# A change to a kernel

A Trainium2 kernel in Tile. Each change is traced through the code before it is run; then its result is given, and at the end why.

## The inputs

From the reference program:

~~~python
D_MODEL = 1024
BATCH = 1
SEQ = 256
DEPTH = 1
BRANCH_W = D_MODEL // 2
POOL_WINDOWS = (2, 4, 8, 16)
N_POOL_GROUPS = len(POOL_WINDOWS)
POOL_GROUP_W = BRANCH_W // N_POOL_GROUPS
DILATED_GROUPS = ((128, 1), (512, 4), (2048, 16))
N_ATT_GROUPS = len(DILATED_GROUPS)
HEAD_DIM = 64
HEADS_PER_GROUP = BRANCH_W // HEAD_DIM
N_ATT_HEADS = N_ATT_GROUPS * HEADS_PER_GROUP
QKV_W = N_ATT_HEADS * HEAD_DIM
Q_BLOCK = 128
NUM_BUCKETS = 32
MAX_DISTANCE = 1024
IN_W = 2 * BRANCH_W + 3 * QKV_W + BRANCH_W + 2 * D_MODEL
RMS_EPS = 1e-6
NEG_INF = -1e30
DEPTH_2 = 2
N_MIXERS = 2
N_CONV_LAYERS = (DEPTH_2 + N_MIXERS - 1) // N_MIXERS
N_ATTN_LAYERS = DEPTH_2 // N_MIXERS
CONV_WIDTH = 3
N_HEADS = 16
N_KV_HEADS = 4
HEAD_DIM_2 = D_MODEL // N_HEADS
GROUP = N_HEADS // N_KV_HEADS
WINDOW = 128
BLOCK = 128
NEG_INF_2 = -1e30
N_BUCKETS = 32
MAX_DISTANCE_2 = 128
PEER_HEADS = 8
N_KEYS = 128
N_EXPERTS = N_KEYS * N_KEYS
PEER_TOPK = 16
QUERY_DIM = 256
SUB_DIM = QUERY_DIM // 2
def setup_inputs(seed=0):
    out = dict(first_inputs(seed))
    for name, value in second_inputs(seed + 1).items():
        if name != "x":
            out[name + "_2"] = value
    return out
def setup_inputs(seed=0):
    import zlib
    import numpy as np
    out = dict(_drawn_inputs(seed))
    spreads = {}
    factors = {'b_gate': 8.0,
     'attn_norm_g_2': 8.0,
     'attn_sink_2': 8.0,
     'rel_bias_2': 8.0,
     'ffn_norm_g_2': 8.0,
     'peer_w_q_2': 3.716,
     'peer_subkeys_2': 3.732,
     'peer_u_2': 4.127,
     'peer_v_2': 3.7,
     'final_norm_g_2': 2.873}
    for name, (base, spread) in spreads.items():
        noise = np.random.default_rng([zlib.crc32(name.encode()), seed]).standard_normal(out[name].shape)
        drawn = base * np.exp(spread * noise) if base else spread * noise
        out[name] = __import__('jax').numpy.asarray(drawn.astype(out[name].dtype))
    for name, factor in factors.items():
        out[name] = (out[name] * factor).astype(out[name].dtype)
    return out
~~~

## The kernel

This version passes the check below. Parts that the changes do not touch are left out, as marked.

~~~python
from contextlib import ExitStack
import numpy as np
import concourse.bass as bass
import concourse.tile as tile
from concourse import mybir
from concourse._compat import with_exitstack
from concourse.masks import make_identity
F32 = mybir.dt.float32
F32R = mybir.dt.float32r
BF16 = mybir.dt.bfloat16
U32 = mybir.dt.uint32
AF = mybir.ActivationFunctionType
OP = mybir.AluOpType
AX = mybir.AxisListType
PSUM = bass.MemoryType.PSUM
T, D, P = 256, 1024, 128
# ... lines 17 to 25 stand in the diff
]
@with_exitstack
def two_blocks(ctx: ExitStack, tc: tile.TileContext, io, out):
    nc = tc.nc
    V, S, G, PE, SY = nc.vector, nc.scalar, nc.gpsimd, nc.tensor, nc.sync
    const = ctx.enter_context(tc.tile_pool(name="const", bufs=1))
    stream = ctx.enter_context(tc.tile_pool(name="stream", bufs=1))
    small = ctx.enter_context(tc.tile_pool(name="small", bufs=2))
    p_mm = ctx.enter_context(tc.tile_pool(name="p_mm", bufs=2, space=PSUM))
    p_tr = ctx.enter_context(tc.tile_pool(name="p_tr", bufs=2, space=PSUM))
    p_acc = ctx.enter_context(tc.tile_pool(name="p_acc", bufs=4, space=PSUM))
    def bank(which, name):
        return which.tile([P, 512], F32, tag="b", name=name)
# ... lines 39 to 45 stand in the diff
    G.iota(iota_f, pattern=[[1, P]], base=0, channel_multiplier=0,
           allow_small_or_imprecise_dtypes=True)
# ... lines 48 to 69 stand in the diff
        S.copy(out=hi, in_=raw)
        on_pool = pool_share and count[0] % pool_share == 0
        (G if on_pool else V).tensor_tensor(out=lo, in0=raw, in1=hi.bitcast(F32), op=OP.subtract)
        return hi, lo
    def products(ps, pairs, first, last):
        n = len(pairs)
        for i, ((ah, al), (bh, bl)) in enumerate(pairs):
            PE.matmul(out=ps, lhsT=ah, rhs=bh, start=first and i == 0, stop=False)
            PE.matmul(out=ps, lhsT=ah, rhs=bl, start=False, stop=False)
            PE.matmul(out=ps, lhsT=al, rhs=bh, start=False, stop=last and i == n - 1)
    def dense_t(src, acts, pool_share=0):
        ah, al = acts
        hi, lo = split(fetch(src), pool_share)
        ps = bank(p_mm, "mm")[:, :T]
# ... lines 84 to 126 stand in the diff
        hi = pool.tile([P, n], F32R, tag=tag + "h", name=tag + "h", bufs=bufs)
        lo = pool.tile([P, n], F32R, tag=tag + "l", name=tag + "l", bufs=bufs)
        S.copy(out=hi, in_=src)
        V.tensor_tensor(out=lo, in0=src, in1=hi.bitcast(F32), op=OP.subtract)
        return hi, lo
    def transpose_p(pool, pieces, name):
        t = pool.tile([P, len(pieces) * P], F32, tag=name, name=name)
        for i in range(0, len(pieces), 4):
            n = min(4, len(pieces) - i)
            ps = bank(p_acc, "tr")
            for m in range(n):
                PE.transpose(ps[:, m * P:(m + 1) * P], pieces[i + m], ident)
            dst = t[:, i * P:(i + n) * P]
            if (i // 4) % 2 == 0:
                S.copy(out=dst, in_=ps[:, :n * P])
            else:
# ... lines 143 to 152 stand in the diff
            pool_scale = b1.tile([P, 4], F32, name="pool_scale")
            SY.dma_start(out=pool_scale, in_=io["pool_scale"])
# ... lines 155 to 173 stand in the diff
                    for kk in range(2):
                        k = 2 * c + kk
                        s = slice(kk * 512, (kk + 1) * 512)
                        for a in range(2):
                            products(acc[a], [((acts[0][:, k, a * P:(a + 1) * P],
                                                acts[1][:, k, a * P:(a + 1) * P]),
# ... lines 180 to 241 stand in the diff
                w = 1
                nxt = w2.tile([P, n], F32, tag="win", name="win")
                V.tensor_tensor(out=nxt[:, 1:n], in0=cur[:, 1:n], in1=cur[:, 0:n - 1], op=OP.add)
                cur, lo, hi = nxt, 1, n
                while w < half:
                    nxt = w2.tile([P, n], F32, tag="win", name="win")
# ... lines 248 to 254 stand in the diff
                PE.matmul(out=ps, lhsT=w_pool[:, g], rhs=pooled, start=True, stop=True)
                y = w2.tile([P, T], F32, tag="y", name="y")
# ... lines 257 to 300 stand in the diff
                S.copy(out=gb, in_=dense_t(io["conv_w_in"][n], acts))
                gc = w2.tile([P, T], F32, tag="gc", name="gc")
                S.copy(out=gc, in_=dense_t(io["conv_w_in"][8 + n], acts))
                pr = w2.tile([P, T + 2], F32, tag="pr", name="pr")
                V.memset(pr[:, 0:1], 0.0)
                V.memset(pr[:, T + 1:T + 2], 0.0)
                V.tensor_tensor(out=pr[:, 1:T + 1], in0=dense_t(io["conv_w_in"][16 + n], acts),
                                in1=gc, op=OP.mult)
                y = w2.tile([P, T], F32, tag="y", name="y")
                V.tensor_scalar(y, pr[:, 0:T], taps[:, 0, n:n + 1], None, op0=OP.mult)
                for w in (1, 2):
                    V.scalar_tensor_tensor(out=y, in0=pr[:, w:w + T], scalar=taps[:, w, n:n + 1],
                                           in1=y, op0=OP.mult, op1=OP.add)
# ... lines 314 to 324 stand in the diff
            bias = b1.tile([P, 16, 384], F32, name="bias2")
# ... lines 326 to 332 stand in the diff
            for n in range(2):
                S.copy(out=k_t[:, n], in_=dense_t(io["attn_w_qk"][8 + n], acts))
            acc = [bank(p_acc, "acc")[:, :256] for _ in range(2)]
            for c in range(2):
                hi, lo = split(fetch(io["attn_w_v"][c]))
                for kk in range(4):
                    k = 4 * c + kk
                    s = slice(kk * 256, (kk + 1) * 256)
                    for a in range(2):
                        products(acc[a], [((acts[0][:, k, a * P:(a + 1) * P],
                                            acts[1][:, k, a * P:(a + 1) * P]),
# ... lines 344 to 396 stand in the diff
                two = es1.enter_context(tc.tile_pool(name="two", bufs=2))
                sv = [one.tile([P, 16, 16], F32, name=f"sv{a}") for a in range(2)]
                si = [one.tile([P, 16, 16], U32, name=f"si{a}") for a in range(2)]
                for n in range(16):
# ... lines 401 to 407 stand in the diff
                    for a in range(2):
                        PE.matmul(out=sc[:, a * P:(a + 1) * P], lhsT=q[:, a * P:(a + 1) * P],
                                  rhs=sk[:, n % 2], start=True, stop=True)
                    for a in range(2):
                        s = sc[:, a * P:(a + 1) * P]
                        rest = two.tile([P, P], F32, tag="rest", name="rest")
                        V.max(out=sv[a][:, n, 0:8], in_=s)
                        V.max_index(out=si[a][:, n, 0:8], in_max=sv[a][:, n, 0:8], in_values=s)
                        V.match_replace(out=rest, in_to_replace=sv[a][:, n, 0:8], in_values=s,
                                        imm_value=LOWEST)
                        V.max(out=sv[a][:, n, 8:16], in_=rest)
                        V.max_index(out=si[a][:, n, 8:16], in_max=sv[a][:, n, 8:16], in_values=rest)
                ij = one.tile([P, 2, T], BF16, name="ij")
                gt = [one.tile([P, T], BF16, name=f"gt{i}") for i in range(3)]
                state = {}
                def candidates(a, part):
                    c = one.tile([P, 4, 112], F32, tag="cand", name="cand")
                    v4 = sv[a].rearrange("q (h p) k -> q h p k", p=2)[:, 4 * part:4 * part + 4]
                    for a0, na, nb, c0 in ((0, 4, 16, 0), (4, 12, 4, 64)):
                        V.tensor_tensor(
                            out=c[:, :, c0:c0 + na * nb].rearrange("q h (a b) -> q h a b", b=nb),
                            in0=v4[:, :, 0, a0:a0 + na].unsqueeze(3).to_broadcast([P, 4, na, nb]),
                            in1=v4[:, :, 1, 0:nb].unsqueeze(2).to_broadcast([P, 4, na, nb]),
                            op=OP.add)
# ... lines 432 to 436 left out
                def best(a, h):
                    c, tv, pos = state["c"][:, h % 4], state["tv"][:, h], state["pos"][:, h]
                    rest = two.tile([P, 112], F32, tag="rest", name="rest")
# ... lines 440 to 504 left out
                def scatter(tg, done):
# ... lines 506 to 519 left out
                    dst = X[:, tg].rearrange("p i t -> p t i")
# ... lines 521 to 526 left out
                for a in range(2):
                    for part in range(2):
                        jobs.append(lambda a=a, part=part: candidates(a, part))
                        jobs += [lambda a=a, h=h: best(a, h) for h in range(4 * part, 4 * part + 4)]
                    jobs.append(lambda a=a: (ranks(a), weights(a)))
                    jobs += [lambda a=a, s=s, p=p: keys(a, s, p) for s in range(2) for p in range(2)]
                    jobs.append(lambda a=a: turn(a))
                J1 = 40
                at = {}
                for i, job in enumerate(jobs):
                    at.setdefault(i * J1 // len(jobs), []).append(job)
                for tg in range(64):
                    at.setdefault(J1 + tg * (P - J1) // 64, []).append(tg)
                ready = 0
                for i in range(P):
                    for job in at.get(i, []):
# ... lines 543 to 547 left out
                    ps = dense_t(io["peer_u"][l, i], acts, 4).rearrange("p (g t) -> p g t", t=4)
                    if ready:
                        h = two.tile([P, 64, 4], F32, tag="h", name="h")
                        S.activation(out=h[:, :ready], in_=ps[:, :ready], func=AF.Gelu)
                        V.tensor_tensor(out=X[:, :ready, i], in0=X[:, :ready, i], in1=h[:, :ready],
                                        op=OP.mult)
                    if ready < 64:
# ... lines 555 to 561 stand in the diff
                    lo = va.tile([P, T], F32R, tag="al", name="al")
                    S.copy(out=hi.rearrange("p (g t) -> p g t", t=4), in_=src)
# ... lines 564 to 582 stand in the diff
    gqa_mixer()
    peer(1)
    finish()
def _bucket(rel, n_buckets, max_distance):
    f = np.float32
    half = n_buckets // 2
    exact = half // 2
    n = np.abs(rel)
    nf = np.maximum(n, 1).astype(f)
    large = exact + (np.log(nf / f(exact)) / f(np.log(max_distance / exact))
                     * f(half - exact)).astype(np.int32)
    large = np.minimum(large, half - 1)
    return np.where(rel > 0, half, 0) + np.where(n < exact, n, large)
def _layout(a):
    f = np.float32
    def cols(w, n0, n1):
        return w[:, n0:n1].reshape(-1, P, (n1 - n0) // P, P).transpose(2, 1, 0, 3).reshape(
            (n1 - n0) // P, P, -1)
# ... lines 601 to 607 stand in the diff
    o["b_gate"] = per_partition(a["b_gate"][0].reshape(-1))
    rel = (np.arange(384) - P)[None, :] - np.arange(P)[:, None]
    bias = np.empty((P, 8, 3, 384), f)
    for g, (n_side, dil) in enumerate(((64, 1), (64, 4), (64, 16))):
        ok = (rel % dil == 0) & (np.abs(rel) <= n_side * dil)
        t = a["rel_bias"][_bucket(rel, 32, 1024)][:, :, 8 * g:8 * g + 8].transpose(0, 2, 1)
        bias[:, :, g] = np.where(ok[:, None, :], t, f(NEG))
    o["bias_1"] = bias
    t = a["rel_bias_2"][_bucket(rel, 32, 128)].transpose(0, 2, 1)
    o["bias_2"] = np.where((np.abs(rel) <= 128)[:, None, :], t, f(NEG))
    o["w_pool"] = a["w_pool"][0].transpose(1, 0, 2)
    o["pool_scale"] = per_partition(a["pool_scale"][0])
    pos = np.arange(T)
    inv = []
    for win in (2, 4, 8, 16):
# ... lines 623 to 645 stand in the diff
    o["peer_v"] = a["peer_v_2"]
    o["final_g"] = a["final_norm_g_2"]
    return {n: np.ascontiguousarray(o[n]) for n in NAMES}
def kernel(**inputs):
    import concourse.bacc as _bacc
    from concourse.bass_utils import run_bass_kernel_spmd as _run
    laid = _layout({n: np.asarray(v) for n, v in inputs.items()})
    nc = _bacc.Bacc("TRN2", target_bir_lowering=False, num_devices=1,
                    dynamic_dma_scratch_size=1024)
    io, arrays = {}, {}
    for n, v in laid.items():
        arrays[f"in_{n}_dram"] = v
        io[n] = nc.dram_tensor(f"in_{n}_dram", v.shape, mybir.dt.from_np(v.dtype),
                               kind="ExternalInput").ap()
    out = nc.dram_tensor("out_0_dram", (1, T, D), F32, kind="ExternalOutput").ap()
    with tile.TileContext(nc) as tc:
        two_blocks(tc, io, out)
    r = _run(nc, [arrays], core_ids=[0])
    return r.results[0]["out_0_dram"]
~~~

## The check

Each version is built for the chip and then run in the instruction-level simulator with its race detector on. The run must end, and the outputs must be finite and agree with the reference within bounds. A version can fail by a data race, a semaphore race, a deadlock, NaN or inf, wrong values, a read of memory that it has not written, or a refusal by the build. The simulator fills memory that was never written with NaN and refuses most reads of bytes that still belong to an earlier tile. Tile gives a tile its slot at its first write; tiles of one tag take their slots in the order in which the code first writes them, while other ready work may be reordered; a deadlock over slots is found when the kernel is built. The race detector takes semaphore waits and drains, with what follows from them, as order. Queue order serves between TensorE's matmuls and transposes, except in the row-tile case below; on another engine it does not order a compute instruction's write after an earlier compute instruction's read, whatever the distance. It also counts as data races, when nothing orders them, two engines on one PSUM bank and 32-partition quadrant, reads included; two matmuls from different row tiles of one tiling mode into one bank and quadrant; and two Pool instructions in which different Q7 cores both read or both write the same 16 partitions, the cores being counted from each operand's start partition. A wait on an engine's compute instruction covers its earlier compute instructions. Most reads of SBUF or PSUM bytes last written under another tensor's name are refused, padding included.

## Change 1, to the kernel above

~~~diff
--- before.py
+++ after.py
@@ -17,9 +17,10 @@
 EPS = 1e-6
 NEG = -1e30
 LOWEST = -3.0e38
+AHEAD = 200
 NAMES = [
     "x", "norm_gain", "w_qk", "w_v", "w_rest", "b_gate", "bias_1", "w_pool", "pool_scale",
-    "inv_count", "w_proj_a", "w_proj_b", "w_out", "final_gain",
+    "inv_count", "w_proj", "w_out", "final_gain",
     "conv_g", "conv_w_in", "conv_w", "conv_w_out",
     "attn_g", "attn_w_qk", "attn_w_v", "attn_sink", "attn_w_o", "bias_2",
     "ffn_g", "peer_w_q", "peer_subkeys", "peer_u", "peer_v", "final_g",
@@ -39,7 +40,9 @@
     ident = const.tile([P, P], F32, name="ident")
     make_identity(nc, ident)
     x = const.tile([P, 2, D], F32, name="x")
-    SY.dma_start(out=x, in_=io["x"].rearrange("(a p) d -> p a d", p=P))
+    sums = [const.tile([P, 2], F32, name=f"ss{a}") for a in range(2)]
+    for a in range(2):
+        (SY, S)[a].dma_start(out=x[:, a], in_=io["x"][a * P:(a + 1) * P])
     xh = const.tile([P, 8, T], F32R, name="xh")
     xl = const.tile([P, 8, T], F32R, name="xl")
     iota_f = const.tile([P, P], BF16, name="iota_f")
@@ -48,22 +51,15 @@
     iota_4 = const.tile([P, P, 4], BF16, name="iota_4")
     G.iota(iota_4, pattern=[[1, P], [0, 4]], base=0, channel_multiplier=0,
            allow_small_or_imprecise_dtypes=True)
-    eps = const.tile([P, 1], F32, name="eps")
-    V.memset(eps, EPS)
-    def param(name, shape):
-        t = const.tile(shape, F32, name="c_" + name)
-        SY.dma_start(out=t, in_=io[name])
-        return t
-    norm_gain = param("norm_gain", [P, 8])
-    conv_g = param("conv_g", [P, 8])
-    attn_g = param("attn_g", [P, 8])
-    ffn_g = param("ffn_g", [P, 2, 8])
     count = [0]
     def fetch(src):
         raw = stream.tile([P, D], F32, tag="raw", name="raw", bufs=4)
         SY.dma_start(out=raw, in_=src)
         return raw
     def split(raw, pool_share=0):
+        with tc.high_priority(offset=AHEAD):
+            return split_now(raw, pool_share)
+    def split_now(raw, pool_share):
         count[0] += 1
         hi = stream.tile([P, D], F32R, tag="hi", name="hi", bufs=2)
         lo = stream.tile([P, D], F32R, tag="lo", name="lo", bufs=2)
@@ -84,43 +80,75 @@
         products(ps, [((hi[:, k * P:(k + 1) * P], lo[:, k * P:(k + 1) * P]), (ah[:, k], al[:, k]))
                       for k in range(8)], True, True)
         return ps
-    def rows_into(acc, act, wt, first, last):
-        (ah, al), (hi, lo) = act, wt
-        for a in range(2):
-            for w, (l, r) in enumerate(((ah, hi), (ah, lo), (al, hi))):
-                for half in range(2):
-                    PE.matmul(out=acc[a][half], lhsT=l[:, a * P:(a + 1) * P],
-                              rhs=r[:, half * 512:(half + 1) * 512],
-                              start=first and w == 0, stop=last and w == 2)
+    def rows_into(acc, n, tile_of, skew=2):
+        late = []
+        def row(i, a, act, wt):
+            (ah, al), (hi, lo) = act, wt
+            s = slice(a * P, (a + 1) * P)
+            for half in range(2):
+                d = slice(half * 512, (half + 1) * 512)
+                for w, (l, r) in enumerate(((ah, hi), (ah, lo), (al, hi))):
+                    PE.matmul(out=acc[a][half], lhsT=l[:, s], rhs=r[:, d],
+                              start=i == 0 and w == 0, stop=i == n - 1 and w == 2)
+        for i in range(n):
+            act, wt = tile_of(i)
+            row(i, 0, act, wt)
+            if i < n - skew:
+                row(i, 1, act, wt)
+            else:
+                late.append((i, act, wt))
+        for i, act, wt in late:
+            row(i, 1, act, wt)
     def accumulators():
         return [[bank(p_acc, "acc") for _ in range(2)] for _ in range(2)]
+    def sum_squares(a, half):
+        k = 4 * a + 2 * half
+        S.activation(out=xl[:, k:k + 2].rearrange("p k t -> p (k t)"),
+                     in_=x[:, a, half * 512:(half + 1) * 512], func=AF.Square,
+                     accum_out=sums[a][:, half:half + 1])
     def add_to_x(acc):
         for a in range(2):
             for half in range(2):
                 s = slice(half * 512, (half + 1) * 512)
                 V.tensor_tensor(out=x[:, a, s], in0=acc[a][half], in1=x[:, a, s], op=OP.add)
-    def inverse_rms(a, scratch):
-        ss = small.tile([P, 1], F32, tag="ss", name="ss")
-        S.activation(out=scratch, in_=x[:, a], func=AF.Square, accum_out=ss)
+                sum_squares(a, half)
+    def inverse_rms(a):
+        ss = sums[a]
+        m = small.tile([P, 1], F32, tag="ms", name="ms")
+        V.tensor_tensor(out=m, in0=ss[:, 0:1], in1=ss[:, 1:2], op=OP.add)
+        V.tensor_scalar(m, m, 1.0 / D, EPS, op0=OP.mult, op1=OP.add)
+        i = small.tile([P, 1], U32, tag="ri", name="ri")
+        V.tensor_scalar(i, m.bitcast(U32), 1, None, op0=OP.logical_shift_right)
         r = small.tile([P, 1], F32, tag="r", name="r")
-        S.activation(out=r, in_=ss, func=AF.Sqrt, bias=eps, scale=1.0 / D)
-        V.reciprocal(out=r, in_=r)
+        V.tensor_scalar(r.bitcast(U32), i, -1.0, float(0x5F3759DF), op0=OP.mult, op1=OP.add)
+        V.tensor_scalar(m, m, -0.5, None, op0=OP.mult)
+        t = small.tile([P, 1], F32, tag="rt", name="rt")
+        for _ in range(3):
+            V.tensor_tensor(out=t, in0=r, in1=r, op=OP.mult)
+            V.tensor_tensor(out=t, in0=t, in1=m, op=OP.mult)
+            V.scalar_tensor_tensor(out=r, in0=t, scalar=1.5, in1=r, op0=OP.add, op1=OP.mult)
         return r
-    def norm_t(gain):
+    def spread(pool, src, tag="spread"):
+        t = pool.tile([P, D], F32, tag=tag, name="spread", bufs=None if tag == "p_t" else 1)
+        SY.dma_start(out=t, in_=src.partition_broadcast(P))
+        return t
+    def norm_t(gain_src):
         with tc.tile_pool(name="nrm", bufs=2) as nrm:
-            xs = []
+            gain = spread(nrm, gain_src)
             for a in range(2):
                 xn = nrm.tile([P, D], F32, tag="xn", name="xn")
-                r = inverse_rms(a, xn)
-                V.tensor_scalar(xn, x[:, a], r, None, op0=OP.mult)
-                xs.append(xn)
-            for k in range(8):
-                ps = bank(p_acc, "tr")[:, :T]
-                for a in range(2):
-                    PE.transpose(ps[:, a * P:(a + 1) * P], xs[a][:, k * P:(k + 1) * P], ident)
-                S.activation(out=xh[:, k], in_=ps, func=AF.Copy, scale=gain[:, k:k + 1])
-                V.scalar_tensor_tensor(out=xl[:, k], in0=ps, scalar=gain[:, k:k + 1],
-                                       in1=xh[:, k].bitcast(F32), op0=OP.mult, op1=OP.subtract)
+                V.scalar_tensor_tensor(out=xn, in0=x[:, a], scalar=inverse_rms(a), in1=gain,
+                                       op0=OP.mult, op1=OP.mult)
+                for q in range(2):
+                    ps = bank(p_mm if a else p_tr, "tr")
+                    for k in range(4):
+                        c = (4 * q + k) * P
+                        PE.transpose(ps[:, k * P:(k + 1) * P], xn[:, c:c + P], ident)
+                    ps = ps.rearrange("p (k t) -> p k t", k=4)
+                    hi = xh[:, 4 * q:4 * q + 4, a * P:(a + 1) * P]
+                    lo = xl[:, 4 * q:4 * q + 4, a * P:(a + 1) * P]
+                    S.copy(out=hi, in_=ps)
+                    V.tensor_tensor(out=lo, in0=ps, in1=hi.bitcast(F32), op=OP.subtract)
         return xh, xl
     def split_act(pool, src, tag, bufs=1):
         n = src.shape[-1]
@@ -143,10 +171,10 @@
                 V.tensor_copy(out=dst, in_=ps[:, :n * P])
         return t
     def first_block():
+        acts = norm_t(io["norm_gain"])
         with ExitStack() as es:
             b1 = es.enter_context(tc.tile_pool(name="b1", bufs=1))
             w2 = es.enter_context(tc.tile_pool(name="w2", bufs=2))
-            acts = norm_t(norm_gain)
             bias = b1.tile([P, 8, 3, 384], F32, name="bias")
             w_pool = b1.tile([P, 4, P], F32, name="w_pool")
             SY.dma_start(out=w_pool, in_=io["w_pool"])
@@ -155,19 +183,15 @@
             b_gate = b1.tile([P, 16], F32, name="b_gate")
             SY.dma_start(out=b_gate, in_=io["b_gate"])
             inv_count = b1.tile([P, 4, T], F32, name="inv_count")
-            q_t = b1.tile([P, 12, T], F32, name="q_t")
-            k_t = b1.tile([P, 12, T], F32, name="k_t")
+            q_t = [b1.tile([P, 3, T], F32, name=f"q_t{i}") for i in range(4)]
+            k_t = [b1.tile([P, 3, T], F32, name=f"k_t{i}") for i in range(4)]
             v_n = b1.tile([P, 2, 3, 512], F32, name="v_n")
-            for n in range(12):
-                ps = dense_t(io["w_qk"][n], acts)
-                S.activation(out=q_t[:, n], in_=ps, func=AF.Copy, scale=0.125)
-                if n == 0:
-                    SY.dma_start(out=bias, in_=io["bias_1"])
-                    SY.dma_start(out=inv_count, in_=io["inv_count"].partition_broadcast(P))
-            for n in range(12):
-                ps = dense_t(io["w_qk"][12 + n], acts)
-                S.copy(out=k_t[:, n], in_=ps)
-            for g in range(3):
+            rz = b1.tile([P, 2, 8], F32, name="rz")
+            u = b1.tile([P, 4, T + 16], F32, name="u")
+            V.memset(u, 0.0)
+            gate_a = b1.tile([P, 4, T], F32, name="gate_a")
+            gate_b = b1.tile([P, 4, T], F32, name="gate_b")
+            def values(g):
                 acc = [bank(p_acc, "acc") for _ in range(2)]
                 for c in range(4):
                     hi, lo = split(fetch(io["w_v"][g, c]))
@@ -180,62 +204,70 @@
                                                (hi[:, s], lo[:, s]))], k == 0, k == 7)
                 for a in range(2):
                     S.copy(out=v_n[:, a, g], in_=acc[a])
-            att = b1.tile([P, 4, T], F32, name="att")
+            def qk(hp, g):
+                n = g * 4 + hp
+                S.activation(out=q_t[hp][:, g], in_=dense_t(io["w_qk"][n], acts), func=AF.Copy,
+                             scale=0.125)
+                S.copy(out=k_t[hp][:, g], in_=dense_t(io["w_qk"][12 + n], acts))
+            def rest(n):
+                ps = dense_t(io["w_rest"][n], acts)
+                dst = u[:, n, 8:8 + T] if n < 4 else (gate_a, gate_b)[n // 4 - 1][:, n % 4]
+                S.copy(out=dst, in_=ps)
             def attend(h):
                 o = 64 * (h % 2)
                 pr = []
                 for a in range(2):
-                    s = w2.tile([P, 3, T], F32, tag="s", name="s")
-                    for lo_g, hi_g in ((0, 2), (2, 3)):
+                    s = w2.tile([P, 3, T], F32, tag="s", name="s", bufs=4)
+                    m = small.tile([P, 2], F32, tag="m", name="m")
+                    for i, (lo_g, hi_g) in enumerate(((0, 2), (2, 3))):
                         ng = hi_g - lo_g
                         ps = bank(p_acc, "sc")[:, :ng * T].rearrange("p (g t) -> p g t", g=ng)
                         for g in range(lo_g, hi_g):
-                            n = g * 4 + h // 2
-                            PE.matmul(out=ps[:, g - lo_g], lhsT=q_t[o:o + 64, n, a * P:(a + 1) * P],
-                                      rhs=k_t[o:o + 64, n], start=True, stop=True)
-                        V.tensor_tensor(out=s[:, lo_g:hi_g], in0=ps,
-                                        in1=bias[:, h, lo_g:hi_g, P - a * P:P - a * P + T], op=OP.add)
+                            PE.matmul(out=ps[:, g - lo_g], lhsT=q_t[h // 2][o:o + 64, g, a * P:(a + 1) * P],
+                                      rhs=k_t[h // 2][o:o + 64, g], start=True, stop=True)
+                        V.tensor_tensor_reduce(
+                            out=s[:, lo_g:hi_g], in0=ps,
+                            in1=bias[:, h, lo_g:hi_g, P - a * P:P - a * P + T], op0=OP.add,
+                            op1=OP.max, scale=1.0, scalar=m[:, 0:1] if i else LOWEST,
+                            accum_out=m[:, i:i + 1])
+                    V.tensor_scalar(m[:, 0:1], m[:, 1:2], -1.0, None, op0=OP.mult)
                     s2 = s.rearrange("p g t -> p (g t)")
-                    m = small.tile([P, 1], F32, tag="m", name="m")
-                    V.tensor_reduce(out=m, in_=s2, axis=AX.X, op=OP.max, negate=True)
-                    z = small.tile([P, 1], F32, tag="z", name="z")
-                    S.activation(out=s2, in_=s2, func=AF.Exp, bias=m, accum_out=z)
-                    V.reciprocal(out=z, in_=z)
-                    V.tensor_scalar(s2, s2, z, None, op0=OP.mult)
+                    S.activation(out=s2, in_=s2, func=AF.Exp, bias=m[:, 0:1],
+                                 accum_out=rz[:, a, h:h + 1])
                     pr.append(s)
-                p_t = transpose_p(w2, [pr[a][:, g, c * P:(c + 1) * P]
-                                       for g in range(3) for c in range(2) for a in range(2)], "p_t")
-                return p_t
-            def weighted(h, p_t, ps):
-                o = 64 * (h % 2)
-                for i in range(6):
-                    PE.matmul(out=ps[o:o + 64, :T], lhsT=v_n[:, i % 2, i // 2, h * 64:(h + 1) * 64],
-                              rhs=p_t[:, i * T:(i + 1) * T], start=i == 0, stop=i == 5)
-            for hp in range(4):
-                ps = bank(p_tr, "pv")
-                for h in (2 * hp, 2 * hp + 1):
-                    weighted(h, attend(h), ps)
-                S.copy(out=att[:, hp], in_=ps[:, :T])
-            u = b1.tile([P, 4, T + 16], F32, name="u")
-            V.memset(u, 0.0)
-            gate_a = b1.tile([P, 4, T], F32, name="gate_a")
-            gate_b = b1.tile([P, 4, T], F32, name="gate_b")
-            gates = b1.tile([P, 16, T], F32, name="gates")
-            for n in range(28):
-                ps = dense_t(io["w_rest"][n], acts)
-                if n < 4:
-                    S.copy(out=u[:, n, 8:8 + T], in_=ps)
-                elif n < 8:
-                    S.copy(out=gate_a[:, n - 4], in_=ps)
-                elif n < 12:
-                    S.copy(out=gate_b[:, n - 8], in_=ps)
-                else:
-                    S.activation(out=gates[:, n - 12], in_=ps, func=AF.Identity,
-                                 bias=b_gate[:, n - 12:n - 11])
+                return transpose_p(w2, [pr[a][:, g, c * P:(c + 1) * P]
+                                        for g in range(3) for c in range(2) for a in range(2)], "p_t")
+            def weighted(h, p_t, pv):
+                for a in range(2):
+                    for i in range(6):
+                        PE.matmul(out=pv[a][:, h * 64:(h + 1) * 64],
+                                  lhsT=p_t[:, i * T + a * P:i * T + (a + 1) * P],
+                                  rhs=v_n[:, i % 2, i // 2, h * 64:(h + 1) * 64],
+                                  start=i == 0, stop=i == 5)
+            ya, yb = [], []
+            for g in range(3):
+                qk(0, g)
+            SY.dma_start(out=bias, in_=io["bias_1"])
+            SY.dma_start(out=inv_count, in_=io["inv_count"].partition_broadcast(P))
+            for g in range(3):
+                values(g)
+            todo = [lambda hp=hp, g=g: qk(hp, g) for hp in range(1, 4) for g in range(3)]
+            todo += [lambda n=n: rest(n) for n in range(12)]
+            pv = [bank(p_tr, "pv") for _ in range(2)]
+            for h in range(8):
+                weighted(h, attend(h), pv)
+                for _ in range(min(len(todo), 2 if h < 6 and h % 2 == 0 else 1 if h < 6 else 5)):
+                    todo.pop(0)()
+            while todo:
+                todo.pop(0)()
+            att = b1.tile([P, 2, 8, 64], F32, name="att")
+            for a in range(2):
+                V.reciprocal(out=rz[:, a], in_=rz[:, a])
+                V.tensor_tensor(out=att[:, a], in0=pv[a].rearrange("p (h d) -> p h d", h=8),
+                                in1=rz[:, a].unsqueeze(2).to_broadcast([P, 8, 64]), op=OP.mult)
             S.activation(out=gate_a, in_=gate_a, func=AF.Silu)
             S.activation(out=gate_b, in_=gate_b, func=AF.Silu)
-            ya = []
-            for g in range(4):
+            def pool_branch(g):
                 half = 1 << g
                 n = T + 16
                 cur = u[:, g]
@@ -248,7 +280,7 @@
                     V.tensor_tensor(out=nxt[:, lo + w:hi - w], in0=cur[:, lo:hi - 2 * w],
                                     in1=cur[:, lo + 2 * w:hi], op=OP.add)
                     cur, lo, hi, w = nxt, lo + w, hi - w, 2 * w
-                pooled = w2.tile([P, T], F32, tag="pooled", name="pooled")
+                pooled = w2.tile([P, T], F32, tag="mg", name="pooled")
                 V.tensor_tensor(out=pooled, in0=cur[:, 8:8 + T], in1=inv_count[:, g], op=OP.mult)
                 V.tensor_tensor(out=pooled, in0=pooled, in1=u[:, g, 8:8 + T], op=OP.subtract)
                 ps = bank(p_tr, "mix")[:, :T]
@@ -257,44 +289,65 @@
                 V.scalar_tensor_tensor(out=y, in0=ps, scalar=pool_scale[:, g:g + 1], in1=gate_a[:, g],
                                        op0=OP.mult, op1=OP.mult)
                 ya.append(split_act(b1, y, f"ya{g}"))
-            yb = []
+            def att_branch(m):
+                y = w2.tile([P, T], F32, tag="y", name="y")
+                ps = bank(p_tr, "at")[:, :T]
+                for a in range(2):
+                    PE.transpose(ps[:, a * P:(a + 1) * P],
+                                 att[:, a, 2 * m:2 * m + 2].rearrange("p h d -> p (h d)"), ident)
+                V.tensor_tensor(out=y, in0=ps, in1=gate_b[:, m], op=OP.mult)
+                yb.append(split_act(b1, y, f"yb{m}"))
+            gates = {}
+            def gate(n, i):
+                c = 8 * i + n
+                gt = w2.tile([P, T], F32, tag=f"gt{i}", name=f"gt{i}")
+                S.activation(out=gt, in_=dense_t(io["w_rest"][12 + c], acts), func=AF.Sigmoid,
+                             bias=b_gate[:, c:c + 1])
+                gates[n, i] = gt
+            def merge(n):
+                hi, lo = split(fetch(io["w_proj"][n]))
+                parts = []
+                for i, act in enumerate((ya, yb)):
+                    y = w2.tile([P, T], F32, tag=("y", "mg")[i], name="y")
+                    ps = bank(p_tr, "pj")[:, :T]
+                    products(ps, [((hi[:, c:c + P], lo[:, c:c + P]), act[k])
+                                  for k, c in enumerate(range(512 * i, 512 * i + 512, P))], True, True)
+                    V.tensor_tensor(out=y, in0=ps, in1=gates[n, i], op=OP.mult)
+                    parts.append(y)
+                V.tensor_tensor(out=parts[0], in0=parts[0], in1=parts[1], op=OP.add)
+                return split_act(b1, parts[0], f"mt{n}")
+            gate(0, 0)
+            gate(0, 1)
+            for g in range(4):
+                pool_branch(g)
+            gate(1, 0)
+            gate(1, 1)
             for m in range(4):
-                y = w2.tile([P, T], F32, tag="y", name="y")
-                V.tensor_tensor(out=y, in0=att[:, m], in1=gate_b[:, m], op=OP.mult)
-                yb.append(split_act(b1, y, f"yb{m}"))
-            S.activation(out=gates, in_=gates, func=AF.Sigmoid)
+                att_branch(m)
+            merged = [merge(0)]
+            def merged_rows(n):
+                if n < 6:
+                    gate(n + 2, 0)
+                    gate(n + 2, 1)
+                if n < 7:
+                    merged.append(merge(n + 1))
+                return merged[n], split(fetch(io["w_out"][n * P:(n + 1) * P]))
             acc = accumulators()
-            for c in range(4):
-                wa = split(fetch(io["w_proj_a"][c]))
-                wb = split(fetch(io["w_proj_b"][c]))
-                for nn in range(2):
-                    n = 2 * c + nn
-                    y = w2.tile([P, T], F32, tag="y", name="y")
-                    mg = w2.tile([P, T], F32, tag="mg", name="mg")
-                    for i, (wt, act) in enumerate(((wa, ya), (wb, yb))):
-                        ps = bank(p_mm, "mm")[:, :T]
-                        products(ps, [((wt[0][:, nn * 512 + k * P:nn * 512 + (k + 1) * P],
-                                        wt[1][:, nn * 512 + k * P:nn * 512 + (k + 1) * P]), act[k])
-                                      for k in range(4)], True, True)
-                        V.tensor_tensor(out=(y, mg)[i], in0=ps, in1=gates[:, 8 * i + n], op=OP.mult)
-                    V.tensor_tensor(out=mg, in0=mg, in1=y, op=OP.add)
-                    act = split_act(w2, mg, "mt", bufs=2)
-                    rows_into(acc, act, split(fetch(io["w_out"][n * P:(n + 1) * P])), n == 0, n == 7)
+            rows_into(acc, 8, merged_rows)
             add_to_x(acc)
-            gain = w2.tile([P, D], F32, tag="p_t", name="gain")
-            SY.dma_start(out=gain, in_=io["final_gain"].partition_broadcast(P))
+            gain = spread(w2, io["final_gain"], "p_t")
             for a in range(2):
-                scratch = w2.tile([P, D], F32, tag="p_t", name="sq")
-                r = inverse_rms(a, scratch)
-                V.scalar_tensor_tensor(out=x[:, a], in0=x[:, a], scalar=r, in1=gain,
+                V.scalar_tensor_tensor(out=x[:, a], in0=x[:, a], scalar=inverse_rms(a), in1=gain,
                                        op0=OP.mult, op1=OP.mult)
+                for half in range(2):
+                    sum_squares(a, half)
     def conv_mixer():
+        acts = norm_t(io["conv_g"])
         with ExitStack() as es:
             cv = es.enter_context(tc.tile_pool(name="cv", bufs=1))
             w2 = es.enter_context(tc.tile_pool(name="cw", bufs=3))
             taps = cv.tile([P, 3, 8], F32, name="taps")
             SY.dma_start(out=taps, in_=io["conv_w"])
-            acts = norm_t(conv_g)
             outs = []
             for n in range(8):
                 gb = w2.tile([P, T], F32, tag="gb", name="gb")
@@ -314,11 +367,10 @@
                 V.tensor_tensor(out=y, in0=y, in1=gb, op=OP.mult)
                 outs.append(split_act(cv, y, f"o{n}"))
             acc = accumulators()
-            for n in range(8):
-                rows_into(acc, outs[n], split(fetch(io["conv_w_out"][n * P:(n + 1) * P])),
-                          n == 0, n == 7)
+            rows_into(acc, 8, lambda n: (outs[n], split(fetch(io["conv_w_out"][n * P:(n + 1) * P]))))
             add_to_x(acc)
     def gqa_mixer():
+        acts = norm_t(io["attn_g"])
         with ExitStack() as es:
             b1 = es.enter_context(tc.tile_pool(name="ga", bufs=1))
             w2 = es.enter_context(tc.tile_pool(name="gw", bufs=2))
@@ -326,7 +378,6 @@
             SY.dma_start(out=bias, in_=io["bias_2"])
             sink = b1.tile([P, 16], F32, name="sink")
             SY.dma_start(out=sink, in_=io["attn_sink"].partition_broadcast(P))
-            acts = norm_t(attn_g)
             k_t = b1.tile([P, 2, T], F32, name="k2_t")
             q_t = b1.tile([P, 8, T], F32, name="q2_t")
             v_n = b1.tile([P, 2, 256], F32, name="v2_n")
@@ -344,53 +395,93 @@
                                            (hi[:, s], lo[:, s]))], k == 0, k == 7)
             for a in range(2):
                 S.copy(out=v_n[:, a], in_=acc[a])
-            outs = []
+            nm = b1.tile([P, 2, 16], F32, name="nm")
+            z = b1.tile([P, 2, 16], F32, name="z")
+            zs = b1.tile([P, 2, 16], F32, name="zs")
+            zh = b1.tile([P, 8, T], F32R, name="zh")
+            zl = b1.tile([P, 8, T], F32R, name="zl")
+            def pair(n, a, pv):
+                m, g = n // 4, n % 4
+                pr = w2.tile([P, 2, T], F32, tag="s2", name="s2", bufs=4)
+                ps = [bank(p_acc, "sc")[:, :T] for _ in range(2)]
+                for e in range(2):
+                    o = 64 * e
+                    PE.matmul(out=ps[e], lhsT=q_t[o:o + 64, n, a * P:(a + 1) * P],
+                              rhs=k_t[o:o + 64, m], start=True, stop=True)
+                for e in range(2):
+                    h = 4 * (2 * m + e) + g
+                    V.tensor_tensor_reduce(
+                        out=pr[:, e], in0=ps[e], in1=bias[:, h, P - a * P:P - a * P + T],
+                        op0=OP.add, op1=OP.max, scale=1.0, scalar=sink[:, h:h + 1],
+                        accum_out=nm[:, a, h:h + 1])
+                h0 = 8 * m + g
+                both = nm[:, a, h0:h0 + 5:4]
+                V.tensor_scalar(both, both, -1.0, None, op0=OP.mult)
+                for e in range(2):
+                    h = h0 + 4 * e
+                    S.activation(out=pr[:, e], in_=pr[:, e], func=AF.Exp, bias=nm[:, a, h:h + 1],
+                                 accum_out=z[:, a, h:h + 1])
+                p_t = transpose_p(w2, [pr[:, e, c * P:(c + 1) * P]
+                                       for e in range(2) for c in range(2)], "p2_t")
+                for e in range(2):
+                    h, kv = h0 + 4 * e, 2 * m + e
+                    for c in range(2):
+                        PE.matmul(out=pv[m][:, (h % 8) * 64:(h % 8 + 1) * 64],
+                                  lhsT=p_t[:, (2 * e + c) * P:(2 * e + c + 1) * P],
+                                  rhs=v_n[:, c, kv * 64:(kv + 1) * 64],
+                                  start=c == 0, stop=c == 1)
+            def heads_out(a, pv):
+                V.tensor_tensor(out=zs[:, a], in0=nm[:, a], in1=sink, op=OP.add)
+                S.activation(out=zs[:, a], in_=zs[:, a], func=AF.Exp)
+                V.tensor_tensor(out=z[:, a], in0=z[:, a], in1=zs[:, a], op=OP.add)
+                V.reciprocal(out=z[:, a], in_=z[:, a])
+                for m in range(2):
+                    att = w2.tile([P, 8, 64], F32, tag="att", name="att")
+                    V.tensor_tensor(out=att, in0=pv[m].rearrange("p (h d) -> p h d", h=8),
+                                    in1=z[:, a, 8 * m:8 * m + 8].unsqueeze(2).to_broadcast([P, 8, 64]),
+                                    op=OP.mult)
+                    att = att.rearrange("p h d -> p (h d)")
+                    ps = bank(p_acc, "tr")
+                    for i in range(4):
+                        PE.transpose(ps[:, i * P:(i + 1) * P], att[:, i * P:(i + 1) * P], ident)
+                    ps = ps.rearrange("p (k t) -> p k t", k=4)
+                    hi = zh[:, 4 * m:4 * m + 4, a * P:(a + 1) * P]
+                    S.copy(out=hi, in_=ps)
+                    V.tensor_tensor(out=zl[:, 4 * m:4 * m + 4, a * P:(a + 1) * P], in0=ps,
+                                    in1=hi.bitcast(F32), op=OP.subtract)
+            acc = [None, None]
+            w_o = []
+            def row(n, a):
+                hi, lo = w_o[n]
+                s = slice(a * P, (a + 1) * P)
+                for half in range(2):
+                    d = slice(half * 512, (half + 1) * 512)
+                    for w, (p, r) in enumerate(((zh, hi), (zh, lo), (zl, hi))):
+                        PE.matmul(out=acc[a][half], lhsT=p[:, n, s], rhs=r[:, d],
+                                  start=n == 0 and w == 0, stop=n == 7 and w == 2)
+            pv = [bank(p_tr, "pv") for _ in range(2)]
             for n in range(8):
                 S.activation(out=q_t[:, n], in_=dense_t(io["attn_w_qk"][n], acts), func=AF.Copy,
                              scale=0.125)
-                kv, g = n // 4, n % 4
-                pv = bank(p_tr, "pv")
-                for e in range(2):
-                    o = 64 * e
-                    h = (2 * kv + e) * 4 + g
-                    pr = w2.tile([P, 2, T], F32, tag="s2", name="s2")
-                    ps = bank(p_acc, "sc").rearrange("p (a t) -> p a t", a=2)
-                    for a in range(2):
-                        PE.matmul(out=ps[:, a], lhsT=q_t[o:o + 64, n, a * P:(a + 1) * P],
-                                  rhs=k_t[o:o + 64, kv], start=True, stop=True)
-                        V.tensor_tensor(out=pr[:, a], in0=ps[:, a],
-                                        in1=bias[:, h, P - a * P:P - a * P + T], op=OP.add)
-                    m = small.tile([P, 2], F32, tag="m2", name="m2")
-                    V.tensor_reduce(out=m, in_=pr, axis=AX.X, op=OP.max)
-                    V.tensor_scalar(m, m, sink[:, h:h + 1], -1.0, op0=OP.max, op1=OP.mult)
-                    z = small.tile([P, 2], F32, tag="z2", name="z2")
-                    zs = small.tile([P, 2], F32, tag="zs", name="zs")
-                    for a in range(2):
-                        S.activation(out=pr[:, a], in_=pr[:, a], func=AF.Exp, bias=m[:, a:a + 1],
-                                     accum_out=z[:, a:a + 1])
-                    S.activation(out=zs, in_=m, func=AF.Exp, bias=sink[:, h:h + 1])
-                    V.tensor_tensor(out=z, in0=z, in1=zs, op=OP.add)
-                    V.reciprocal(out=z, in_=z)
-                    for a in range(2):
-                        V.tensor_scalar(pr[:, a], pr[:, a], z[:, a:a + 1], None, op0=OP.mult)
-                    p_t = transpose_p(w2, [pr[:, a, c * P:(c + 1) * P]
-                                           for c in range(2) for a in range(2)], "p2_t")
-                    for c in range(2):
-                        PE.matmul(out=pv[o:o + 64, :T],
-                                  lhsT=v_n[:, c, (2 * kv + e) * 64:(2 * kv + e + 1) * 64],
-                                  rhs=p_t[:, c * T:(c + 1) * T], start=c == 0, stop=c == 1)
-                y = w2.tile([P, T], F32, tag="y2", name="y2")
-                V.tensor_copy(out=y, in_=pv[:, :T])
-                outs.append(split_act(b1, y, f"z{n}"))
-            acc = accumulators()
+                if n:
+                    pair(n - 1, 0, pv)
+            pair(7, 0, pv)
+            heads_out(0, pv)
+            pv = [bank(p_tr, "pv") for _ in range(2)]
+            acc[0] = [bank(p_acc, "acc") for _ in range(2)]
             for n in range(8):
-                rows_into(acc, outs[n], split(fetch(io["attn_w_o"][n * P:(n + 1) * P])),
-                          n == 0, n == 7)
+                pair(n, 1, pv)
+                w_o.append(split_act(b1, fetch(io["attn_w_o"][n * P:(n + 1) * P]), f"wo{n}"))
+                row(n, 0)
+            heads_out(1, pv)
+            acc[1] = [bank(p_acc, "acc") for _ in range(2)]
+            for n in range(8):
+                row(n, 1)
             add_to_x(acc)
     def peer(l):
+        acts = norm_t(io["ffn_g"][l])
         with ExitStack() as es:
             big = es.enter_context(tc.tile_pool(name="big", bufs=1))
-            acts = norm_t(ffn_g[:, l])
             X = big.tile([P, 64, P, 4], F32, name="X")
             with ExitStack() as es1:
                 one = es1.enter_context(tc.tile_pool(name="one", bufs=1))
@@ -401,7 +492,7 @@
                     if n % 2 == 0:
                         sk = two.tile([P, 2, P], F32, tag="sk", name="sk")
                         SY.dma_start(out=sk, in_=io["peer_subkeys"][l][:, n:n + 2])
-                    ps = dense_t(io["peer_w_q"][l, n], acts)
+                    ps = dense_t(io["peer_w_q"][l, n], acts, 2)
                     q = two.tile([P, T], F32, tag="q", name="q")
                     S.copy(out=q, in_=ps)
                     sc = bank(p_acc, "sc")
@@ -555,7 +646,7 @@
                         S.activation(out=X[:, ready:, i], in_=ps[:, ready:], func=AF.Gelu)
             with tc.tile_pool(name="va", bufs=2) as va:
                 acc = accumulators()
-                for i in range(P):
+                def chosen(i):
                     wt = split(fetch(io["peer_v"][l, i * P:(i + 1) * P]))
                     src = X[:, :, i]
                     hi = va.tile([P, T], F32R, tag="ah", name="ah")
@@ -564,19 +655,21 @@
                     V.tensor_tensor(out=lo.rearrange("p (g t) -> p g t", t=4), in0=src,
                                     in1=hi.bitcast(F32).rearrange("p (g t) -> p g t", t=4),
                                     op=OP.subtract)
-                    rows_into(acc, (hi, lo), wt, i == 0, i == P - 1)
+                    return (hi, lo), wt
+                rows_into(acc, P, chosen)
                 add_to_x(acc)
     def finish():
         with tc.tile_pool(name="fin", bufs=1) as fin:
-            gain = fin.tile([P, D], F32, name="gain2")
-            SY.dma_start(out=gain, in_=io["final_g"].partition_broadcast(P))
+            gain = spread(fin, io["final_g"])
             dst = out.rearrange("b (a p) d -> p (b a) d", p=P)
             for a in range(2):
                 y = fin.tile([P, D], F32, name=f"y{a}")
-                r = inverse_rms(a, y)
-                V.scalar_tensor_tensor(out=y, in0=x[:, a], scalar=r, in1=gain,
+                V.scalar_tensor_tensor(out=y, in0=x[:, a], scalar=inverse_rms(a), in1=gain,
                                        op0=OP.mult, op1=OP.mult)
                 (SY if a else S).dma_start(out=dst[:, a], in_=y)
+    for a in range(2):
+        for half in range(2):
+            sum_squares(a, half)
     first_block()
     conv_mixer()
     peer(0)
@@ -601,7 +694,7 @@
     def per_partition(v):
         return v.reshape(-1, P).T
     w = a["w_in"][0]
-    o = {"x": a["x"][0], "norm_gain": per_partition(a["norm_gain"][0])}
+    o = {"x": a["x"][0], "norm_gain": a["norm_gain"][0]}
     o["w_qk"] = np.concatenate([cols(w, 1024, 2560), cols(w, 2560, 4096)])
     o["w_v"] = w[:, 4096:5632].reshape(4, 2, P, 3, 512).transpose(3, 0, 2, 1, 4).reshape(3, 4, P, D)
     o["w_rest"] = np.concatenate([cols(w, 0, 1024), cols(w, 5632, 8192)])
@@ -623,23 +716,23 @@
         n = np.minimum(pos + win // 2 - 1, T - 1) - np.maximum(pos - win // 2, 0) + 1
         inv.append(f(1.0) / n.astype(f))
     o["inv_count"] = np.stack(inv).astype(f)
-    for n in ("w_proj_a", "w_proj_b"):
-        o[n] = a[n][0].reshape(4, P, 4, 2, P).transpose(2, 1, 3, 0, 4).reshape(4, P, D)
+    o["w_proj"] = np.stack([a[n][0].reshape(4, P, 8, P).transpose(2, 1, 0, 3)
+                            for n in ("w_proj_a", "w_proj_b")], 2).reshape(8, P, D)
     o["w_out"] = a["w_out"][0]
     o["final_gain"] = a["final_gain"]
-    o["conv_g"] = per_partition(a["conv_norm_g_2"][0])
+    o["conv_g"] = a["conv_norm_g_2"][0]
     o["conv_w_in"] = cols(a["conv_w_in_2"][0], 0, 3072)
     o["conv_w"] = a["conv_w_2"][0].reshape(3, 8, P).transpose(2, 0, 1)
     o["conv_w_out"] = a["conv_w_out_2"][0]
-    o["attn_g"] = per_partition(a["attn_norm_g_2"][0])
+    o["attn_g"] = a["attn_norm_g_2"][0]
     w = a["attn_w_qkv_2"][0]
     perm = np.concatenate([np.arange(64) + 64 * ((2 * m + e) * 4 + g)
                            for m in range(2) for g in range(4) for e in range(2)])
     o["attn_w_qk"] = np.concatenate([cols(w[:, perm], 0, 1024), cols(w, 1024, 1280)])
     o["attn_w_v"] = w[:, 1280:].reshape(2, 4, P, 256).transpose(0, 2, 1, 3).reshape(2, P, D)
     o["attn_sink"] = a["attn_sink_2"][0]
-    o["attn_w_o"] = a["attn_w_o_2"][0][perm]
-    o["ffn_g"] = a["ffn_norm_g_2"].reshape(2, 8, P).transpose(2, 0, 1)
+    o["attn_w_o"] = a["attn_w_o_2"][0]
+    o["ffn_g"] = a["ffn_norm_g_2"]
     o["peer_w_q"] = np.stack([cols(m, 0, 2048) for m in a["peer_w_q_2"]])
     o["peer_subkeys"] = a["peer_subkeys_2"].reshape(2, 16, P, P).transpose(0, 3, 1, 2)
     o["peer_u"] = a["peer_u_2"].reshape(2, P, P, 8, P).transpose(0, 1, 4, 3, 2).reshape(2, P, P, D)
~~~

### Trace

1. Hunks in order.
- Header: `AHEAD`, merged `w_proj`, `x` loaded in two DMAs, `sums[a]` added, `eps` and `param` removed, `split` under `high_priority` (stream tags `hi`/`lo`, `bufs=2`).
- `rows_into`: callback form, the a=1 rows of the last two tiles deferred.
- `sum_squares`: Square into `xl` as scratch. `inverse_rms`: bit-trick seed and three Newton steps.
- `spread`, `norm_t`: gain broadcast, transposes into `p_tr` (a=0) or `p_mm` (a=1).
- `first_block`: interleaved `qk`/`rest`/`attend`, `tensor_tensor_reduce`, `s` with `bufs=4`, two `pv` banks in `p_tr`, lazy gates `gt0`/`gt1`, `merge`.
- `conv_mixer`, `peer`, `finish`: new calls. One `dense_t` gets `pool_share` 2.
- `gqa_mixer`: `pair`, `heads_out`, `row`, eight `wo{n}` splits in `b1`, `acc[0]` opened early in `p_acc`.
- `_layout`: gains unpermuted, `w_proj`, `attn_w_o` without `perm`.

2. `rows_into` slots. With n=8 the late rows are i=6 and 7, holding two `hi`/`lo` pairs. In `first_block`, `tile_of(6)` calls `merge(7)` before the `w_out[6]` split, and `tile_of(7)` makes only the `w_out[7]` split. That split takes the slot of the `w_proj[7]` pair, whose readers precede it. Two live pairs fit `bufs=2`. In `peer`, `va` has `bufs=2`, so `ah`/`al` for i=126 and 127 also fit. Per bank, `start` falls on i=0 and `stop` on i=n-1, and for a=1 the order is 0..5, 6, 7.

3. `sum_squares`. k = 0, 2, 4, 6, each 2×256 = 512 elements, covering `xl`. `x` is written by the two DMAs before the first call. `sums` is refreshed after every `add_to_x` and after the final-gain scaling. The scratch writes follow the last `acts` read under Tile's dependencies on `xl`, and `norm_t` rewrites every (q, a) piece: k 0..7, columns 0..255.

4. `inverse_rms`. `i = bits>>1` is a shift, exact on raw bits. The seed `-i + 0x5F3759DF` is computed in fp32 near 1e9, rounding about 128 units in 2^23 per binade, small against a seed error near 3.4%. `m` becomes -x/2, and r·(1.5 + r²·m) is the Newton step: 3e-2, 2e-3, 5e-6, then rounding level. The precision is sufficient. Writing through `r.bitcast(U32)` converts a positive value below 2^31.

5. `first_block` attention. `todo` pops per head: 2,1,2,1,2,1,5,5. Head 2 needs `qk(1, 0..2)`: three popped after heads 0 and 1. Head 4 needs six, head 6 nine: both met. `rest` 0..9 follow, and 10 and 11 drain in the `while`. The max is chained: i=0 seeds `LOWEST` into `m[:,0]`, i=1 seeds from it into `m[:,1]`, negated into `m[:,0]`. In `pv[a]` the eight groups run one after another, and a new `start` clears bits and not data, as the Trainium skill's "PSUM — Partial Sum Buffer" states, so finished heads survive. No other `p_tr` tile is opened until `att` reads `pv`. Can score matmuls of row tiles 0 and 64 share a bank unordered? Each tile has one `o`, and a reused slot waits for the readers of the earlier tile.

6. Gates. `gt0`, `gt1` have two slots. Order: gate 0, gate 1, `merge(0)`, gate 2, `merge(1)`, gate 3. Gate n+2 is written after `merge(n)` is emitted, so a slot is on its way to release. `w_proj[n]` is laid out [p, i, k, col], matching `range(512*i, 512*i+512, P)`. During `rows_into`, `p_acc` holds four accumulators while gates use `p_mm` and `merge` uses `p_tr`: no fifth request.

7. `gqa_mixer` banks. `p_acc` has four slots under tag "b". Second loop, n=0: `pair` takes two `sc` banks, then one `tr` bank for four pieces, then `row(0,0)` first writes both `acc[0]` banks, held until `add_to_x`. For n=1..7 two slots remain: `sc[0]`, `sc[1]`, released after the two reduces, then `tr`. The reduces need nothing from `tr`, so the ring turns. `heads_out(1)` uses two `tr` banks, then `acc[1]` takes the two free slots. The slots suffice. `ps[0]` and `ps[1]` are live together, which puts the two row tiles in separate banks. Head h = 8m+4e+g gives columns (h%8)·64 of `pv[m]`, natural order, agreeing with the unpermuted `attn_w_o`. The sink term is exp(sink − max), as before.

8. SBUF in `gqa_mixer`, bytes per partition. Is the growth too large?
- const: `ident` 512, `x` 8192, `xh`+`xl` 16384, `iota_f` 256, `iota_4` 1024, `sums` small: about 26,450.
- stream: 16384 + 8192 + 8192 = 32,768. small: under 1,000.
- `ga`: `bias2` 24,576, `k_t` 2048, `q_t` 8192, `v_n` 2048, `zh`+`zl` 16,384, `wo` 8×2×4096 = 65,536, small tiles about 500: 119,300.
- `gw`: `s2` 4×2048, `p2_t` 2×2048, `att` 2×2048 = 16,384.
Total about 196,000, against 224 KiB = 229,376 less the 1024 scratch. It fits.

9. SBUF in `first_block`.
- `b1`: `bias` 8·3·384·4 = 36,864; `w_pool` 2048; `inv_count` 4096; `q_t`+`k_t` 24,576; `v_n` 12,288; `u` 4352; `gate_a`+`gate_b` 8192; `att` 4096; `ya`+`yb` 16,384; `mt` 16,384; small about 200. Sum 129,480.
- `w2`: `s` 4×3072 = 12,288; `p_t` 2×6144 = 12,288; `win` 2176; `y`, `mg`, `gt0`, `gt1` 2048 each = 8192. Sum 34,944.
With 60,200 of permanent pools: about 224,640, against 228,352. The margin is about 3,700 bytes, within padding allowance. For comparison, the old version: `b1` carried `gates` 16,384 instead of `mt`, the same total; `w2` had `s` 6144, `p_t` 12,288, `win` 2176, `pooled`, `y`, `mg` 6144, `mt` 4096 = 30,848, with `nrm` (8192) opened inside it. That peak was 39,040 against 34,944 now, and `norm_t` has moved outside the pools. The new peak is the lower one.

10. Operand legality. `tensor_tensor_reduce` takes one PSUM input, one SBUF input and a pointer scalar: within the one-PSUM-input rule of that same page. Whether its `scalar` seeds the reduction and whether `scale` touches the output, the Trainium skill does not say. In `norm_t` and `heads_out`, ScalarE and VectorE read one bank, but the subtract reads `hi`, the copy's output, which orders them. The GpSimd subtract has SBUF operands `raw`, `hi`, `lo` all from partition 0. `V.tensor_scalar(m[:,0:1], m[:,1:2], ...)` writes what the preceding reduce read; it depends on that reduce's accumulator output, so a wait lies between them. `spread` with tag "p_t" passes `bufs=None` and inherits two slots of 6144 bytes.

11. Remaining question: can `high_priority` hoist a split into a slot deadlock? Tiles of `hi` are first written in code order, and step 2 found each release depends only on earlier-emitted matmuls. In `gqa_mixer` the fetched `raw` tiles of `attn_w_o` are consumed at once by `split_act`.

12. Weighing. No certain fault emerged. The riskiest new accesses are the `p_acc` ring with `acc[0]` held, closed by `ps = [bank(p_acc, "sc")[:, :T] for _ in range(2)]` needing only the two free slots, and the `xl` scratch, closed by the full rewrite of `lo` in `norm_t`. Residual risks are a build refusal of the new reduce, the integer casts or space, then a race around the accumulator outputs. The forecast is a pass.

Verdict before the run: it passes the check (chance of passing: 62 in 100).

### Result

The version passed the check.

## Why change 1 passed

A near version failed with a data race:

~~~text
PsumBankConflict: PSUM bank conflict (core 0): PE WRITE(sc_14338) and the earlier PE WRITE(sc_14338) both use PSUM bank 6, partitions 0-31, and nothing orders them: the earlier instruction is PE instruction #9379 and engine PE is only synchronized with PE instructions through #9354. PSUM collision: two Tensor Engine matmuls from different row tiles (stationary operands at SBUF partitions 0 and 64, tiling mode 64x128) write the same PSUM bank quadrant (partitions 0-127 and 0-127) without ordering. The PE array runs different row tiles of one tiling mode concurrently; on trn2 this is NRT error 1004 (PSUM_COLLISION) at 4 or more fp32 columns per matmul and silently wrong sums at 1-2 columns.
[cut]
~~~

From that version to this one:

~~~diff
--- before.py
+++ after.py
@@ -404,13 +404,13 @@
                 m, g = n // 4, n % 4
                 pr = w2.tile([P, 2, T], F32, tag="s2", name="s2", bufs=4)
-                ps = bank(p_acc, "sc").rearrange("p (e t) -> p e t", e=2)
+                ps = [bank(p_acc, "sc")[:, :T] for _ in range(2)]
                 for e in range(2):
                     o = 64 * e
-                    PE.matmul(out=ps[:, e], lhsT=q_t[o:o + 64, n, a * P:(a + 1) * P],
+                    PE.matmul(out=ps[e], lhsT=q_t[o:o + 64, n, a * P:(a + 1) * P],
                               rhs=k_t[o:o + 64, m], start=True, stop=True)
                 for e in range(2):
                     h = 4 * (2 * m + e) + g
                     V.tensor_tensor_reduce(
-                        out=pr[:, e], in0=ps[:, e], in1=bias[:, h, P - a * P:P - a * P + T],
+                        out=pr[:, e], in0=ps[e], in1=bias[:, h, P - a * P:P - a * P + T],
                         op0=OP.add, op1=OP.max, scale=1.0, scalar=sink[:, h:h + 1],
                         accum_out=nm[:, a, h:h + 1])
~~~

The most fragile place is the pair of score matmuls in `pair`. They take `lhsT=q_t[o:o + 64, n, ...]` with `o = 64 * e`, so the stationary operands start at SBUF partitions 0 and 64, two row tiles, and both outputs span all 128 PSUM partitions. The rule comes from the check's code of races and from the Trainium skill's "PSUM — Partial Sum Buffer": different row tiles must not access one bank at the same time, and queue order does not separate them.

The near version had `ps = bank(p_acc, "sc").rearrange("p (e t) -> p e t", e=2)`, both halves in one bank. Its message names two PE writes of `sc_14338` to bank 6, "stationary operands at SBUF partitions 0 and 64, tiling mode 64x128". Disjoint columns did not help. Message and page agree.

The passing line is `ps = [bank(p_acc, "sc")[:, :T] for _ in range(2)]`. `ps[0]` and `ps[1]` are two tiles, live together until their reduces, so each row tile writes its own bank. The second bank is available: `p_acc` has 4 slots and `acc[0]` holds 2. In `attend`, and in the earlier `gqa_mixer`, each `sc` bank received a single `o`. Behaviour on the chip: not run.

The trace in hindsight. Step 7 decided it: `ps[0]` and `ps[1]` live together put the two row tiles in separate banks. Step 12 named that line, but for slot count rather than the bank conflict.

In step 9 the fit rested on the 3,700-byte margin; the build confirmed the fit, not the figure.

Step 10 (reduce seeding, `bufs=None`) rested on guesses. The result settles, in the simulator, the reduce, the integer casts, space and the accumulator ordering.

To carry over. When a change places matmuls of one tiling mode whose `lhsT` slices start at different partitions (0 and 64) with no wait or explicit drain between them, check that they do not write one PSUM bank and quadrant, for instance by giving each its own PSUM tile, since disjoint columns there still collide. Then count that the pool has a slot for the extra bank beside any accumulators held open.
